# A change to a kernel

A Trainium2 kernel in raw Bass. Each change is traced through the code before it is run; then its result is given, and at the end why.

## The inputs

From the reference program:

~~~python
D_MODEL = 1024
BATCH = 1
SEQ = 256
DEPTH = 1
HEAD_DIM = 64
MIX_WIDTH = D_MODEL
A_WIDTH = D_MODEL // 4
A_HEADS = A_WIDTH // HEAD_DIM
A_DK = HEAD_DIM
A_DV = HEAD_DIM
B_WIDTH = D_MODEL // 2
B_BLOCKS = B_WIDTH // HEAD_DIM
B_CONV = 4
LRU_C = 8.0
C_WIDTH = MIX_WIDTH - A_WIDTH - B_WIDTH
C_HEADS = C_WIDTH // HEAD_DIM
C_DV = HEAD_DIM
C_DK = C_DV // 2
C_GATE_RANK = 16
C_GATE_NORM = 16.0
CHUNK = 64
D_FF = 2688
FFN_CONV = 3
EPS = 1e-6
F_FLOOR = 1e-20
IN_SIZES = (A_HEADS * A_DK, A_HEADS * A_DK, A_HEADS * A_DV, A_HEADS * A_DV,
            B_WIDTH, B_WIDTH,
            C_HEADS * C_DK, C_HEADS * C_DK, C_WIDTH, C_WIDTH, C_GATE_RANK)
IN_SPLITS = tuple(int(s) for s in np.cumsum(IN_SIZES)[:-1])
IN_COLS = int(sum(IN_SIZES))
DEPTH_2 = 2
BLK = 128
GRID_W = 64
WIN_HEADS = 4
WIN_KV_HEADS = 2
WINDOW = 128
MLA_HEADS = 4
MLA_Q_RANK = 256
MLA_KV_RANK = 128
MLA_NOPE = 64
MLA_ROPE = 32
MLA_V = 64
AX_HEADS = 4
AX_KV_HEADS = 2
DIFF_HEADS = 4
DIFF_QK = 32
def setup_inputs(seed=0):
    out = dict(first_inputs(seed))
    for name, value in second_inputs(seed + 1).items():
        if name != "x":
            out[name + "_2"] = value
    return out
def setup_inputs(seed=0):
    import zlib
    import numpy as np
    out = dict(_drawn_inputs(seed))
    spreads = {}
    factors = {'hgrn_norm': 3.765,
     'rg_b_a': 8.0,
     'rg_b_x': 4.866,
     'gla_b_gate': 4.128,
     'gla_norm': 3.719,
     'win_sink_2': 8.0,
     'mla_q_norm_2': 8.0,
     'mla_kv_norm_2': 8.0,
     'ax_q_norm_2': 8.0,
     'ax_k_norm_2': 8.0,
     'diff_subln_2': 8.0}
    for name, (base, spread) in spreads.items():
        noise = np.random.default_rng([zlib.crc32(name.encode()), seed]).standard_normal(out[name].shape)
        drawn = base * np.exp(spread * noise) if base else spread * noise
        out[name] = jnp.asarray(drawn.astype(out[name].dtype))
    for name, factor in factors.items():
        out[name] = (out[name] * factor).astype(out[name].dtype)
    return out
~~~

## The kernel

This version passes the check below. Parts that the changes do not touch are left out, as marked.

~~~python
from contextlib import ExitStack
import numpy as np
import concourse.bass as bass
from concourse import mybir
from concourse.alu_op_type import AluOpType as ALU
F32 = mybir.dt.float32
BF16 = mybir.dt.bfloat16
I32 = mybir.dt.int32
F32R = mybir.dt.float32r
ACT = mybir.ActivationFunctionType
X = mybir.AxisListType.X
P = 128
S = 256
M = S // P
D = 1024
KD = D // P
HALF = 512
HD = 64
A_Q, A_F, A_I, A_G, B_X, B_G, C_Q, C_K, C_V, C_G, C_LR = 0, 256, 512, 768, 1024, 1536, 2048, 2176, 2304, 2560, 2816
IN1 = 2832
LR_RANK = 16
DFF1 = 2688
FT1 = DFF1 // P
EPS1 = 1e-6
F_FLOOR = 1e-20
LEVELS = [1, 2, 4, 8, 16, 32, 64, 128]
CHUNK = 64
BANK_HEADS = [[(0, 0, 64, 0), (2, 0, 64, 1), (4, 0, 32, 2)],
# ... lines 29 to 31 left out
BANK_SLOT = [0, 3, 6, 7]
LAYERS = 2
IN2 = 2208
WIN_Q, WIN_K, WIN_V = 0, 256, 384
MLA_Q, MLA_KV, MLA_KR = 512, 768, 896
AX_Q, AX_V = 928, 1312
DF_Q, DF_K, DF_V = 1440, 1696, 1952
NOPE, ROPE = 64, 32
DFF2 = 2816
FT2 = DFF2 // P
EPS2 = 1e-5
ALPHA = float((2 * LAYERS) ** 0.25)
WCOLS = 256
# ... lines 45 to 55 left out
    def angles(pos, dim):
        inv = (np.float32(10000.0) ** (-np.arange(0, dim, 2, dtype=np.float32) / np.float32(dim))).astype(np.float32)
        a = pos.astype(np.float32)[:, None] * inv[None, :]
        return np.cos(a).astype(np.float32), np.sin(a).astype(np.float32)
# ... lines 60 to 63 left out
    rope = np.stack([cm, sm, cr, cc, sr, sc], 1)
# ... lines 65 to 76 left out
CONSTS = {"ident": (P, P), "win_bias": (P, M, 4, S), "dif_bias": (P, M, 4, S), "rope": (P, M, 6, 16),
          "masks": (P, 7, P), "keep": (P, 2, 3, S), "lam_init": (LAYERS, 2)}
class Counter:
    def __init__(self, nc, ctx, name):
        self.sem, self.n = ctx.enter_context(nc.semaphore(name)), 0
    def tick(self, ins, by=1):
        ins.then_inc(self.sem, by)
        self.n += by
        return (self, self.n)
def program(nc, A, C, out):
    ctx = ExitStack()
    with ctx:
        def sb(name, shape, dt=F32):
            return ctx.enter_context(nc.sbuf_tensor(name, shape, dt))
        pe, act, dve, pool, sp = nc.tensor, nc.scalar, nc.vector, nc.gpsimd, nc.sync
        bank = [ctx.enter_context(nc.psum_tensor(f"bank{i}", [P, HALF], F32)) for i in range(8)]
        counters = []
        def counter(name):
            counters.append(Counter(nc, ctx, name))
            return counters[-1]
        c_pe, c_act, c_dve, c_pool = (counter(n) for n in ("pe_steps", "act_steps", "dve_steps", "pool_steps"))
        c_gu = [counter(f"gate_up_loaded{i}") for i in range(2)]
        c_dn = [counter(f"down_loaded{i}") for i in range(2)]
        c_gu_hi = [counter(f"gate_up_hi{i}") for i in range(2)]
        c_dn_hi = [counter(f"down_hi{i}") for i in range(2)]
        c_gu_lo = [counter(f"gate_up_split{i}") for i in range(2)]
        c_dn_lo = [counter(f"down_split{i}") for i in range(2)]
        c_gate, c_up, c_down, c_conv, c_gelu, c_prod, c_ahi, c_alo = (counter(n) for n in (
            "gate_done", "up_done", "down_done", "conv_done", "nonlin_done", "product_done", "product_hi", "product_split"))
        c_par = counter("parameters_loaded")
        c_gain = counter("gains_loaded")
        c_gain2, c_row2, c_ln2 = counter("layer_gains_loaded"), counter("layer_rows_loaded"), counter("layer_ln_loaded")
        c_ident = counter("identity_loaded")
        c_uq = counter("mla_weights_loaded")
        c_row = counter("rows_loaded")
        c_lng = counter("ln_rows_loaded")
        c_out = counter("output_stored")
        def need(eng, *marks):
            best = {}
            for c, v in marks:
                best[id(c)] = (c, max(v, best.get(id(c), (c, 0))[1]))
            for c, v in best.values():
                if v > 0:
                    eng.wait_ge(c.sem, v)
        def did(eng, ins):
            return {id(pe): c_pe, id(act): c_act, id(dve): c_dve, id(pool): c_pool}[id(eng)].tick(ins)
        def fresh_counters():
            nc.all_engine_barrier()
            for c in counters:
                if c not in (c_gain, c_row, c_lng):
                    sp.sem_clear(c.sem)
                    c.n = 0
            nc.all_engine_barrier()
            ring_state.update(next=0, staged_free=[[], []], split_free=[[], []], dn_staged_free=[[], []], dn_split_free=[[], []])
            x_ok.clear()
        st_gu = [sb(f"st_gu{i}", [P, KD * WCOLS]) for i in range(2)]
        hi_gu = [sb(f"hi_gu{i}", [P, KD * WCOLS], F32R) for i in range(2)]
        lo_gu = [sb(f"lo_gu{i}", [P, KD * WCOLS], F32R) for i in range(2)]
        st_dn = [sb(f"st_dn{i}", [P, D]) for i in range(2)]
        hi_dn = [sb(f"hi_dn{i}", [P, D], F32R) for i in range(2)]
        lo_dn = [sb(f"lo_dn{i}", [P, D], F32R) for i in range(2)]
        x = sb("x", [P, M, D])
        n = sb("n", [P, M, D])
# ... lines 140 to 149 left out
        rows = sb("rows", [P, P])
# ... lines 151 to 153 left out
        lnT = sb("lnT", [P, 6, KD])
        gb = sb("gb", [P, 2, D])
# ... lines 156 to 164 left out
            def __init__(self):
                self.at = 0
# ... lines 167 to 178 left out
        def bc(ap, axis, count):
            shape = list(ap.shape)
            shape.insert(axis, count)
            return ap.unsqueeze(axis).to_broadcast(shape)
        def all_partitions(ap1d, width):
            return ap1d.rearrange("(a n) -> a n", a=1).to_broadcast([P, width])
        ring_state = {"next": 0, "staged_free": [[], []], "split_free": [[], []], "dn_staged_free": [[], []], "dn_split_free": [[], []]}
        def mm3(o, lhs, rhs, start, stop, **kw):
            pe.matmul(o, lhs[0], rhs[0], start=start, stop=False, **kw)
            pe.matmul(o, lhs[0], rhs[1], start=False, stop=False, **kw)
            return pe.matmul(o, lhs[1], rhs[0], start=False, stop=stop, **kw)
        def prepare(dram, width=WCOLS):
            i = ring_state["next"]
            ring_state["next"] = 1 - i
            need(sp, *ring_state["staged_free"][i])
            v = st_gu[i][:, :].rearrange("p (k n) -> p k n", k=KD)
            ld = c_gu[i].tick(sp.dma_start(v[:, :, 0:width], dram.rearrange("(k p) n -> p k n", p=P)), 16)
            hv = hi_gu[i][:, :].rearrange("p (k n) -> p k n", k=KD)
            lv = lo_gu[i][:, :].rearrange("p (k n) -> p k n", k=KD)
            need(act, ld, *ring_state["split_free"][i])
            h = c_gu_hi[i].tick(act.activation(hv[:, :, 0:width], v[:, :, 0:width], ACT.Copy))
            need(dve, h)
            lo = c_gu_lo[i].tick(dve.tensor_tensor(lv[:, :, 0:width], v[:, :, 0:width], hv[:, :, 0:width].bitcast(F32), ALU.subtract))
            ring_state["staged_free"][i] = [lo]
            return i, lo, width, hv, lv
        x_ok = []
        def transpose_tiles(src, gain, bias, src_done, extra=()):
            temps = [act32[:, 0, :], act32[:, 1, :], conv[:, 0, :], conv[:, 1, :]]
            freed = [list(extra) for _ in range(4)]
            tmp_free = [()] * 4
            full_ok, hi_ok = {}, {}
            def full(k):
                b = 4 + k % 4
                need(pe, *freed[k % 4], *(src_done if len(src_done) < 4 else src_done[2 * (k // 4):2 * (k // 4) + 2]))
                for m in range(M):
                    t = pe.transpose(bank[b][:, m * P:(m + 1) * P], src[:, m, k * P:(k + 1) * P], ident[:, :])
                full_ok[k] = t = did(pe, t)
                if bias:
                    e = (dve, act)[k % 2]
                    need(e, t, *tmp_free[k % 4])
                    if e is dve:
                        f = did(dve, dve.tensor_scalar(temps[k % 4], bank[b][:, 0:S], gain(k), bias(k), ALU.mult, ALU.add))
                    else:
                        f = did(act, act.activation(temps[k % 4], bank[b][:, 0:S], ACT.Identity, scale=gain(k), bias=bias(k)))
                    freed[k % 4] = [f]
                    full_ok[k] = f
            def high(k):
                ps = temps[k % 4] if bias else bank[4 + k % 4][:, 0:S]
                need(act, full_ok[k])
                hi = xTh[:, k, :]
                hi_ok[k] = did(act, act.activation(hi, ps, ACT.Copy, scale=gain(k)) if gain and not bias else act.activation(hi, ps, ACT.Copy))
            def low(k):
                ps = temps[k % 4] if bias else bank[4 + k % 4][:, 0:S]
                hi, lo = xTh[:, k, :].bitcast(F32), xTl[:, k, :]
                need(dve, hi_ok[k], full_ok[k])
                if gain and not bias:
                    d = dve.scalar_tensor_tensor(out=lo, in0=ps, scalar=gain(k), in1=hi, op0=ALU.mult, op1=ALU.subtract)
                else:
                    d = dve.tensor_tensor(lo, ps, hi, ALU.subtract)
                d = did(dve, d)
                if bias:
                    tmp_free[k % 4] = (d,)
                else:
                    freed[k % 4] = [d]
                return d
            for k in range(KD + 2):
                if k < KD:
                    full(k)
                if 1 <= k <= KD:
                    high(k - 1)
                if 2 <= k:
                    d = low(k - 2)
            return [d, hi_ok[KD - 1]]
        def norm(added, alpha, eps, centred, gain, bias, token_gain=None):
            nonlocal x_ok
            act.preload_act_table(ACT.Sqrt)
            if added:
                need(dve, *added, *x_ok)
            yd = []
            for m in range(M):
                if added:
                    for h in range(2):
                        xs = x[:, m, h * HALF:(h + 1) * HALF]
                        yd.append(did(dve, dve.scalar_tensor_tensor(out=xs, in0=xs, scalar=alpha, in1=bank[2 * m + h][:, :],
                                                                    op0=ALU.mult, op1=ALU.add)))
                for h in range(2):
                    need(dve, *yd[2 * m + h:2 * m + h + 1])
                    k = did(dve, dve.bn_stats(stats[:, m, h, :], x[:, m, h * HALF:(h + 1) * HALF]))
            for m in range(M):
                need(dve, k)
                did(dve, dve.bn_aggr(mv[:, m, :], stats[:, m, :, :].rearrange("p a b -> p (a b)")))
            k = (c_dve, c_dve.n)
            need(dve, k)
            if centred:
                k = did(dve, dve.tensor_scalar(ms[:, :], mv[:, :, 1], eps, None, ALU.add))
            else:
                k = did(dve, dve.tensor_tensor(ms[:, :], mv[:, :, 0], mv[:, :, 0], ALU.mult))
                need(dve, k)
                k = did(dve, dve.scalar_tensor_tensor(out=ms[:, :], in0=ms[:, :], scalar=eps, in1=mv[:, :, 1], op0=ALU.add, op1=ALU.add))
            need(act, k)
            k = did(act, act.activation(sd[:, :], ms[:, :], ACT.Sqrt))
            need(dve, k)
            k = did(dve, dve.reciprocal(rs[:, :], sd[:, :]))
            if centred:
                need(dve, k)
                k = did(dve, dve.scalar_tensor_tensor(out=nmr[:, :], in0=mv[:, :, 0], scalar=-1.0, in1=rs[:, :], op0=ALU.mult, op1=ALU.mult))
            need(act, k)
            need(dve, k)
            nd = []
            for q in range(2):
                qs_ = slice(q * HALF, (q + 1) * HALF)
                for m, e in enumerate((act, dve)):
                    if e is dve:
                        if centred:
                            i = dve.tensor_scalar(n[:, m, qs_], x[:, m, qs_], rs[:, m:m + 1], nmr[:, m:m + 1], ALU.mult, ALU.add)
                        else:
                            i = dve.tensor_scalar(n[:, m, qs_], x[:, m, qs_], rs[:, m:m + 1], None, ALU.mult)
                    elif centred:
                        i = act.activation(n[:, m, qs_], x[:, m, qs_], ACT.Identity, scale=rs[:, m:m + 1], bias=nmr[:, m:m + 1])
                    else:
                        i = act.activation(n[:, m, qs_], x[:, m, qs_], ACT.Copy, scale=rs[:, m:m + 1])
                    nd.append(did(e, i))
            done = transpose_tiles(n, gain, bias, nd)
            if token_gain:
                need(pool, token_gain, *nd)
                for m in range(M):
                    k = did(pool, pool.tensor_tensor(x[:, m, :], n[:, m, :], gb[:, 0, :], ALU.mult))
                    if bias:
                        need(pool, k)
                        k = did(pool, pool.tensor_tensor(x[:, m, :], x[:, m, :], gb[:, 1, :], ALU.add))
                x_ok = [k]
            return done
        def token_chunk(prepared, out_of, ready):
            slot, split, width, hv, lv = prepared
            need(pe, split, *ready)
            for m in range(M):
                ms_ = slice(m * P, (m + 1) * P)
                for k in range(KD):
                    i = mm3(out_of(m), (xTh[:, k, ms_], xTl[:, k, ms_]), (hv[:, k, 0:width], lv[:, k, 0:width]), k == 0, k == KD - 1)
            t = did(pe, i)
            ring_state["split_free"][slot] = [t]
            return t
        def out_product(w_dram, ahead, ready):
            chunks = list(ahead)
            for c in range(D // WCOLS):
                t = token_chunk(chunks[c], lambda m: bank[2 * m + c // 2][:, (c % 2) * WCOLS:(c % 2 + 1) * WCOLS], ready)
                if c + 2 < D // WCOLS:
                    chunks.append(prepare(w_dram[:, (c + 2) * WCOLS:(c + 3) * WCOLS]))
            return [t]
        def gu_view(buf, i):
            return buf[i][:, :].rearrange("p (w k n) -> p w k n", w=2, k=KD)
        def ffn_ahead(gate_w, up_w, down_w):
            ring_state["next"] = 0
            for t in range(2):
                need(sp, *ring_state["staged_free"][t])
                for w, dram in ((0, gate_w), (1, up_w)):
                    c_gu[t].tick(sp.dma_start(gu_view(st_gu, t)[:, w], dram(t).rearrange("(k p) n -> p k n", p=P)), 16)
                need(sp, *ring_state["dn_staged_free"][t])
                c_dn[t].tick(sp.dma_start(st_dn[t][:, :], down_w(t)), 16)
            for t in range(2):
                for loaded, hi_c, lo_c, staged, hi, lo, free in ((c_gu, c_gu_hi, c_gu_lo, st_gu, hi_gu, lo_gu, "split_free"),
                                                                 (c_dn, c_dn_hi, c_dn_lo, st_dn, hi_dn, lo_dn, "dn_split_free")):
                    need(act, (loaded[t], loaded[t].n), *ring_state[free][t])
                    h = hi_c[t].tick(act.activation(hi[t][:, :], staged[t][:, :], ACT.Copy))
                    need(dve, h)
                    lo_c[t].tick(dve.tensor_tensor(lo[t][:, :], staged[t][:, :], hi[t][:, :].bitcast(F32), ALU.subtract))
        def ffn(gate_w, up_w, down_w, tiles, ready, convolved):
            base = {id(c): c.n for c in counters}
            turns = -(-tiles // 2)
            def at(c, count):
                return base[id(c)] + count
            need(pe, *ready)
            for b in range(4):
                pe.matmul(bank[b][:, :], zeros[:, 0:P], zeros[:, :], start=True, stop=False, skip_group_check=True)
            need(dve, *ready)
            need(act, *ready)
            def split_next(it, t, which):
                if which == "gu":
                    act.wait_ge(c_gu[t].sem, at(c_gu[t], it * 32 + 32))
                    act.wait_ge(c_up.sem, at(c_up, it * 2 + t + 1))
                    act.activation(hi_gu[t][:, :], st_gu[t][:, :], ACT.Copy).then_inc(c_gu_hi[t].sem, 1)
                    dve.wait_ge(c_gu_hi[t].sem, at(c_gu_hi[t], it + 1))
                    dve.tensor_tensor(lo_gu[t][:, :], st_gu[t][:, :], hi_gu[t][:, :].bitcast(F32), ALU.subtract).then_inc(c_gu_lo[t].sem, 1)
                else:
                    act.wait_ge(c_dn[t].sem, at(c_dn[t], it * 16 + 16))
                    act.wait_ge(c_down.sem, at(c_down, it * 2 + t + 1))
                    act.activation(hi_dn[t][:, :], st_dn[t][:, :], ACT.Copy).then_inc(c_dn_hi[t].sem, 1)
                    dve.wait_ge(c_dn_hi[t].sem, at(c_dn_hi[t], it + 1))
                    dve.tensor_tensor(lo_dn[t][:, :], st_dn[t][:, :], hi_dn[t][:, :].bitcast(F32), ALU.subtract).then_inc(c_dn_lo[t].sem, 1)
            def turn(it, here, ahead):
                for t in range(ahead):
                    sp.wait_ge(c_gu_lo[t].sem, at(c_gu_lo[t], it))
                    for w, dram in ((0, gate_w), (1, up_w)):
                        sp.dma_start(gu_view(st_gu, t)[:, w], dram(it * 2 + (2 + t)).rearrange("(k p) n -> p k n", p=P)).then_inc(c_gu[t].sem, 16)
                for t in range(ahead):
                    sp.wait_ge(c_dn_lo[t].sem, at(c_dn_lo[t], it))
                    sp.dma_start(st_dn[t][:, :], down_w(it * 2 + (2 + t))).then_inc(c_dn[t].sem, 16)
                for t in range(here):
                    g, u = bank[4 + t], bank[6 + t]
                    hv, lv = gu_view(hi_gu, t), gu_view(lo_gu, t)
                    pe.wait_ge(c_gu_lo[t].sem, at(c_gu_lo[t], it))
                    for w, b, c in ((0, g, c_gate), (1, u, c_up)):
                        for k in range(KD):
# ... lines 382 to 384 left out
                    if convolved:
                        tap_at = (lambda tap: parc[:, tap, bass.ds(it * 2 + t, 1)])
                        act.activation(conv[:, t, :], g[:, 0:S], ACT.Identity, scale=tap_at(2), bias=tap_at(3)).then_inc(c_conv.sem, 1)
                        for tap in (1, 0):
                            lag = 2 - tap
# ... lines 390 to 401 left out
                    act.wait_ge(c_prod.sem, at(c_prod, it * 2 + t + 1))
                    act.activation(actTh[:, t, :], act32[:, t, :], ACT.Copy).then_inc(c_ahi.sem, 1)
                    dve.wait_ge(c_ahi.sem, at(c_ahi, it * 2 + t + 1))
                    dve.tensor_tensor(actTl[:, t, :], act32[:, t, :], actTh[:, t, :].bitcast(F32), ALU.subtract).then_inc(c_alo.sem, 1)
                    if t < ahead:
                        split_next(it, t, "gu")
                for t in range(here):
                    pe.wait_ge(c_alo.sem, at(c_alo, it * 2 + t + 1))
                    pe.wait_ge(c_dn_lo[t].sem, at(c_dn_lo[t], it))
                    for m in range(M):
                        for h in range(2):
# ... lines 413 to 425 left out
            for t in range(2):
                uses = (tiles + 1 - t) // 2 - 1
                for cs, per in ((c_gu, 32), (c_dn, 16), (c_gu_hi, 1), (c_dn_hi, 1), (c_gu_lo, 1), (c_dn_lo, 1)):
                    cs[t].n += per * uses
            for c, per in ((c_gate, 1), (c_up, 1), (c_down, 1), (c_gelu, 1), (c_prod, 1), (c_ahi, 1), (c_alo, 1), (c_conv, 3 if convolved else 0)):
                c.n += per * tiles
            for b in range(4):
                i = pe.matmul(bank[b][:, :], zeros[:, 0:P], zeros[:, :], start=False, stop=True, skip_group_check=True)
            t = did(pe, i)
            ring_state.update(next=0, staged_free=[[(c_gu_lo[i], c_gu_lo[i].n)] for i in range(2)], split_free=[[t], [t]],
                              dn_staged_free=[[(c_dn_lo[i], c_dn_lo[i].n)] for i in range(2)], dn_split_free=[[t], [t]])
            return [t]
        def layer(l):
            at = 0
            gv = {}
            for name, width in (("mla_q_norm_2", 256), ("mla_kv_norm_2", 128), ("ax_q_norm_2", 64), ("ax_k_norm_2", 64),
                                ("diff_subln_2", 64), ("win_sink_2", 4)):
                gv[name] = gains[:, at:at + width]
                c_gain2.tick(act.dma_start(gv[name], all_partitions(A[name][l], width)), 16)
                at += width
            gv["lam"] = gains[:, at:at + 128]
            c_gain2.tick(act.dma_start(gv["lam"], all_partitions(A["diff_lambda_2"][l].rearrange("a b -> (a b)"), 128)), 16)
            at += 128
            gv["init"] = gains[:, at:at + 2]
            gains_in = c_gain2.tick(act.dma_start(gv["init"], all_partitions(C["lam_init"][l], 2)), 16)
            c_row2.tick(act.dma_start(rows[0:24, :], A["ln_g_2"][l].rearrange("a (k p) -> (a k) p", p=P)), 16)
            rows_in = c_row2.tick(act.dma_start(rows[24:48, :], A["ln_b_2"][l].rearrange("a (k p) -> (a k) p", p=P)), 16)
            need(pe, rows_in)
            t = did(pe, pe.transpose(bank[4][:, 0:48], rows[0:48, :], ident[0:48, 0:48]))
            need(dve, t)
            ln_ok = did(dve, dve.tensor_copy(lnT[:, :, :].rearrange("p a b -> p (a b)"), bank[4][:, 0:48]))
            need(act, ln_ok)
            def ln_rows(i, free):
                need(sp, *free)
                c_ln2.tick(sp.dma_start(gb[:, 0, :], all_partitions(A["ln_g_2"][l, i], D)), 16)
                return c_ln2.tick(sp.dma_start(gb[:, 1, :], all_partitions(A["ln_b_2"][l, i], D)), 16)
            def swiglu_weights(i):
                wgu, wd = A["ffn_w_gu_2"][l, i], A["ffn_w_down_2"][l, i]
                return (lambda j: wgu[:, bass.ds(j * P, P)], lambda j: wgu[:, bass.ds(j * P + DFF2, P)],
                        lambda j: wd[bass.ds(j * P, P), :])
            gb_in = ln_rows(0, ())
            ffn_ahead(*swiglu_weights(0))
            summed = ffn(*swiglu_weights(0), FT2, [ln_ok], False)
            W2 = A["w_in_2"][l]
            starts = list(range(0, IN2, WCOLS))
            def w_in_chunk(c):
                return prepare(W2[:, starts[c]:min(starts[c] + WCOLS, IN2)], min(WCOLS, IN2 - starts[c]))
            prepared = [w_in_chunk(0), w_in_chunk(1)]
            done = norm(summed, ALPHA, EPS2, True, lambda k: lnT[:, 0, k:k + 1], lambda k: lnT[:, 3, k:k + 1], token_gain=gb_in)
            freed = [list(done), list(done)]
            chunk_ok = []
            for ci, c0 in enumerate(starts):
                width = min(WCOLS, IN2 - c0)
                b0 = 2 * (ci % 2)
                t = token_chunk(prepared[ci], lambda m: bank[b0 + m][:, 0:width], freed[ci % 2])
                need(dve, t)
                need(act, t)
                k1 = did(dve, dve.tensor_copy(proj[:, 0, c0:c0 + width], bank[b0][:, 0:width]))
                k2_ = did(act, act.activation(proj[:, 1, c0:c0 + width], bank[b0 + 1][:, 0:width], ACT.Copy))
                freed[ci % 2] = [k1, k2_]
                chunk_ok += [k1, k2_]
                if ci + 2 < len(starts):
                    prepared.append(w_in_chunk(ci + 2))
            W2o = A["w_out_2"][l]
            out_ahead = [prepare(W2o[:, c * WCOLS:(c + 1) * WCOLS]) for c in range(2)]
            wuq3 = st_dn[0][:, 0:768].rearrange("p (k n) -> p k n", k=2)
            wukv2 = st_dn[1][:, 0:HALF]
            need(sp, *ring_state["dn_staged_free"][0], *ring_state["dn_staged_free"][1])
            uq_in = c_uq.tick(sp.dma_start(wuq3, A["mla_w_uq_2"][l].rearrange("(k p) n -> p k n", p=P)), 16)
            ukv_in = c_uq.tick(sp.dma_start(wukv2, A["mla_w_ukv_2"][l]), 16)
            gb_in = ln_rows(1, x_ok)
            need(dve, gains_in)
            lp = gv["lam"].rearrange("p (a b) -> p a b", a=4)
            lsum, lexp, lam = small[:, 0, 0:2], small[:, 1, 0:2], small[:, 2, 0:1]
            k = did(dve, dve.tensor_tensor(sq2[:, 0:64].rearrange("p (a b) -> p a b", a=2), lp[:, 0:4:2, :], lp[:, 1:4:2, :], ALU.mult))
            need(dve, k)
            k = did(dve, dve.tensor_reduce(lsum, sq2[:, 0:64].rearrange("p (a b) -> p a b", a=2), X, ALU.add))
            need(act, k)
            k = did(act, act.activation(lexp, lsum, ACT.Exp))
            need(dve, k)
            k = did(dve, dve.tensor_tensor(lam, lexp[:, 0:1], lexp[:, 1:2], ALU.subtract))
            need(dve, k)
            lam_ok = did(dve, dve.tensor_tensor(lam, lam, gv["init"][:, 0:1], ALU.add))
            nsink = small[:, 3, 0:4]
            sink_ok = did(dve, dve.tensor_scalar(nsink, gv["win_sink_2"], -1.0, None, ALU.mult))
            mq = n[:, :, 0:384].rearrange("p m (h d) -> p m h d", d=96)
            mkk = n[:, :, 384:768].rearrange("p m (h d) -> p m h d", d=96)
            mv_ = n[:, :, 768:1024].rearrange("p m (h d) -> p m h d", d=HD)
            hr = hq[:, :, 8:16]
            mark = {}
            tr_free = {6: tuple(done), 7: tuple(done)}
            def sums_of_squares():
                need(act, *chunk_ok, gains_in)
                for m in range(M):
                    did(act, act.activation(cn[m][:, 0:256], proj[:, m, MLA_Q:MLA_Q + 256], ACT.Square, accum_out=hq[:, m, 0:1]))
                    k = did(act, act.activation(cn[m][:, 256:384], proj[:, m, MLA_KV:MLA_KV + 128], ACT.Square, accum_out=hq[:, m, 1:2]))
                mark["sq"] = k
                for m in range(M):
                    need(dve, (c_dve, c_dve.n))
                    k = did(dve, dve.tensor_tensor(sq2, proj[:, m, AX_Q:AX_Q + 384], proj[:, m, AX_Q:AX_Q + 384], ALU.mult))
                    need(dve, k)
                    k = did(dve, dve.tensor_reduce(hq[:, m, 2:8], sq2.rearrange("p (h d) -> p h d", d=HD), X, ALU.add))
            def rstd():
                need(dve, mark["sq"], (c_dve, c_dve.n))
                did(dve, dve.tensor_scalar(hr[:, :, 0:1], hq[:, :, 0:1], 1.0 / 256, EPS2, ALU.mult, ALU.add))
                did(dve, dve.tensor_scalar(hr[:, :, 1:2], hq[:, :, 1:2], 1.0 / 128, EPS2, ALU.mult, ALU.add))
                k = did(dve, dve.tensor_scalar(hr[:, :, 2:8], hq[:, :, 2:8], 1.0 / HD, EPS2, ALU.mult, ALU.add))
                need(act, k)
                mark["sd"] = did(act, act.activation(hr, hr, ACT.Sqrt))
            def latents():
                need(dve, mark["sd"])
                k = did(dve, dve.reciprocal(hr, hr))
                need(dve, k)
                for m in range(M):
                    did(dve, dve.scalar_tensor_tensor(out=cn[m][:, 0:256], in0=proj[:, m, MLA_Q:MLA_Q + 256], scalar=hr[:, m, 0:1],
                                                      in1=gv["mla_q_norm_2"], op0=ALU.mult, op1=ALU.mult))
                    mark["cn"] = did(dve, dve.scalar_tensor_tensor(out=cn[m][:, 256:384], in0=proj[:, m, MLA_KV:MLA_KV + 128],
                                                                   scalar=hr[:, m, 1:2], in1=gv["mla_kv_norm_2"], op0=ALU.mult, op1=ALU.mult))
            def axial_gains():
                need(pool, *chunk_ok, mark["cn"])
                for m in range(M):
                    axh = proj[:, m, AX_Q:AX_Q + 384].rearrange("p (h d) -> p h d", d=HD)
                    k = did(pool, pool.tensor_tensor(axh, axh, bc(hr[:, m, 2:8], 2, HD), ALU.mult))
                    need(pool, k)
                    did(pool, pool.tensor_tensor(axh[:, 0:4], axh[:, 0:4], bc(gv["ax_q_norm_2"], 1, 4), ALU.mult))
                    did(pool, pool.tensor_tensor(axh[:, 4:6], axh[:, 4:6], bc(gv["ax_k_norm_2"], 1, 2), ALU.mult))
# ... lines 552 to 783 left out
            need(dve, k)
            k = did(dve, dve.tensor_scalar(hq[:, :, 0:4], hq[:, :, 0:4], gv["init"][:, 1:2], None, ALU.mult))
            need(dve, k)
            for m in range(M):
                d3 = om[m][:, 768:1024].rearrange("p (h d) -> p h d", d=HD)
                k = did(dve, dve.tensor_tensor(d3, d3, bc(hq[:, m, 0:4], 2, HD), ALU.mult))
                need(dve, k)
                k = did(dve, dve.tensor_tensor(d3, d3, bc(gv["diff_subln_2"], 1, 4), ALU.mult))
            ct = transpose_tiles(gbo, None, None, [k], extra=(*tr_free[6], *tr_free[7]))
            summed = out_product(W2o, out_ahead, [*ct, *[z for d_ in (bank_s, bank_t) for v in d_.values() for z in v]])
            ffn_ahead(*swiglu_weights(1))
            done = norm(summed, ALPHA, EPS2, True, lambda k: lnT[:, 1, k:k + 1], lambda k: lnT[:, 4, k:k + 1], token_gain=gb_in)
            gb_in = ln_rows(2, x_ok)
            summed = ffn(*swiglu_weights(1), FT2, done, False)
            norm(summed, ALPHA, EPS2, True, lambda k: lnT[:, 2, k:k + 1], lambda k: lnT[:, 5, k:k + 1], token_gain=gb_in)
        def scatter_rows(dst_rows, at, dram1d, count):
            c_row.tick(pool.dma_start(dst_rows[at:at + count, :], dram1d.rearrange("(a n) -> a n", n=P)), 16)
        ident_in = c_ident.tick(sp.dma_start(ident[:, :], C["ident"]), 16)
        k0 = did(pool, pool.memset(zeros[:, :], 0.0))
        c = Carve()
        o_tok = n
# ... lines 805 to 818 left out
        PARS = [("norm_mix", 8), ("norm_ffn", 8), ("norm_final", 8), ("rg_b_a", 4), ("rg_b_x", 4), ("rg_lambda", 4),
                ("rg_conv_w", 16), ("rg_conv_b", 4), ("gla_b_gate", 1), ("hgrn_lower_bounds", 2)]
        off, at = {}, 0
# ... lines 822 to 830 left out
        rows_in = (c_row, c_row.n)
        def load_x(m):
            return c_out.tick(sp.dma_start(x[:, m, :], A["x"][0, m * P:(m + 1) * P, :]), 16)
# ... lines 834 to 845 left out
        par_ok = did(dve, dve.tensor_copy(parc[:, :, :].rearrange("p a b -> p (a b)"), bank[0][:, P:P + 4 * FT1]))
        def col(name, i=0, count=1):
            return par1[:, off[name] + i:off[name] + i + count]
        need(act, par_ok)
# ... lines 850 to 853 left out
        W = A["w_in"][0]
        prepared = [prepare(W[:, A_Q:A_Q + 256]), prepare(W[:, A_F:A_F + 256])]
        hT_ok = norm([], 1.0, EPS1, False, lambda k: col("norm_mix", k), None)
# ... lines 857 to 877 left out
        def xp(b):
            return xpv[:, b // 2, b % 2, :]
# ... lines 880 to 895 left out
        t_freed = {}
        def t_block(chunk, c0, width, b, evacuate):
            slot, split, _, hv, lv = chunk
            need(pe, split)
# ... lines 900 to 906 left out
            return t, e
        def copy_by(eng, dst, scale=None):
            def go(src, t):
                need(eng, t)
                if eng is dve:
                    return did(dve, dve.tensor_copy(dst, src) if scale is None else dve.tensor_scalar(dst, src, scale, None, ALU.mult))
                return did(act, act.activation(dst, src, ACT.Copy) if scale is None else act.activation(dst, src, ACT.Copy, scale=scale))
            return go
# ... lines 915 to 925 left out
        prepared = [prepare(W[:, c0:c0 + WCOLS]) for c0 in rest[0:2]]
# ... lines 927 to 1029 left out
        rg_ok = did(dve, dve.tensor_tensor(xTl[:, 2:6, :], gi, xTh[:, 2:6, :].bitcast(F32), ALU.subtract))
# ... lines 1031 to 1125 left out
        for j, dst in enumerate((0, 1, 6, 7)):
# ... lines 1127 to 1129 left out
            t = did(pe, i)
            need(act, t)
            k = did(act, act.activation(xTh[:, dst, :], bank[b][:, 0:S], ACT.Copy))
            need(dve, k)
            k = did(dve, dve.tensor_tensor(xTl[:, dst, :], bank[b][:, 0:S], xTh[:, dst, :].bitcast(F32), ALU.subtract))
        summed = out_product(A["w_out"][0], out_ahead, [k, rg_ok])
        need(pool, rg_ok)
        g_in = c_lng.tick(pool.dma_start(gb[:, 0, :], all_partitions(A["norm_final"], D)), 16)
        Wg, Wv, Wd = A["ffn_w_gate"][0], A["ffn_w_val"][0], A["ffn_w_down"][0]
        geglu = (lambda j: Wg[:, bass.ds(j * P, P)], lambda j: Wv[:, bass.ds(j * P, P)], lambda j: Wd[bass.ds(j * P, P), :])
        ffn_ahead(*geglu)
        hT_ok = norm(summed, 1.0, EPS1, False, lambda k: col("norm_ffn", k), None)
        summed = ffn(*geglu, FT1, hT_ok, True)
        norm(summed, 1.0, EPS1, False, lambda k: col("norm_final", k), None, token_gain=g_in)
        c2 = Carve()
        win_bias, dif_bias = c2(M, 4, S), c2(M, 4, S)
        rope = c2(M, 6 * 16)
        qT, kT = c2(4, S), c2(4, S)
        qT2, kT2 = c2(4, S), c2(4, S)
        cT = c2(3, S)
# ... lines 1150 to 1152 left out
        sq2 = c2(384)
        cn = [t_[:, :, :].rearrange("p a b -> p (a b)")[:, 0:384] for t_ in (conv, nonlin)]
        rt = act32[:, :, :].rearrange("p a b -> p (a b)")[:, 0:384].rearrange("p (a b c) -> p a b c", a=M, b=2)
        gains = c2(256 + 128 + 64 + 64 + 64 + 4 + 128 + 2)
        hq = c2(M, 16)
        SCALE_A, SCALE_B, SCALE_C, SCALE_D = HD ** -0.5, (NOPE + ROPE) ** -0.5, HD ** -0.5, 32 ** -0.5
        fresh_counters()
        sp.dma_start(win_bias, C["win_bias"]).then_inc(c_par.sem, 16)
        sp.dma_start(dif_bias, C["dif_bias"]).then_inc(c_par.sem, 16)
        sp.dma_start(rope, C["rope"].rearrange("p m a b -> p m (a b)")).then_inc(c_par.sem, 16)
        sp.wait_ge(c_par.sem, 48)
        with nc.Fori(0, LAYERS) as l:
            fresh_counters()
            layer(l)
        c_out.n = 0
        fresh_counters()
        for m in range(M):
            t = c_out.tick(sp.dma_start(out[0, m * P:(m + 1) * P, :], x[:, m, :]), 16)
        need(sp, t)
_INS = ["x", "norm_mix", "w_in", "hgrn_lower_bounds", "hgrn_norm", "rg_conv_w", "rg_conv_b", "rg_w_a", "rg_b_a", "rg_w_x",
        "rg_b_x", "rg_lambda", "gla_w_gate_up", "gla_b_gate", "gla_norm", "w_out", "norm_ffn", "ffn_w_gate", "ffn_w_val",
        "ffn_conv_w", "ffn_conv_b", "ffn_w_down", "norm_final", "w_in_2", "win_sink_2", "mla_q_norm_2", "mla_w_uq_2",
        "mla_kv_norm_2", "mla_w_ukv_2", "ax_q_norm_2", "ax_k_norm_2", "diff_lambda_2", "diff_subln_2", "w_out_2",
        "ffn_w_gu_2", "ffn_w_down_2", "ln_g_2", "ln_b_2"]
def kernel(**inputs):
    import numpy as _np
    import concourse.bacc as _bacc
    from concourse.bass_utils import run_bass_kernel_spmd as _run
    nc = _bacc.Bacc("TRN2", target_bir_lowering=False, num_devices=1)
    arrays, aps, consts = {}, {}, {}
    for name in _INS:
        a = _np.ascontiguousarray(inputs[name])
        arrays[f"in_{name}"] = a
        aps[name] = nc.dram_tensor(f"in_{name}", a.shape, mybir.dt.from_np(a.dtype), kind="ExternalInput").ap()
    for name, a in constants().items():
        arrays[f"const_{name}"] = a
        consts[name] = nc.dram_tensor(f"const_{name}", a.shape, mybir.dt.from_np(a.dtype), kind="ExternalInput").ap()
    out = nc.dram_tensor("out", (1, S, D), F32, kind="ExternalOutput").ap()
# ... lines 1191 to 1194 left out
~~~

## The check

Each version is built for the chip and then run in the instruction-level simulator with its race detector on. The run must end, and the outputs must be finite and agree with the reference within bounds. A version can fail by a data race, a semaphore race, a deadlock, NaN or inf, wrong values, a read of memory that it has not written, or a refusal by the build. The simulator fills memory that was never written with NaN and refuses most reads of bytes that still belong to an earlier tile.

## Change 1, to the kernel above

~~~diff
--- before.py
+++ after.py
@@ -120,12 +120,18 @@
                     eng.wait_ge(c.sem, v)
         def did(eng, ins):
             return {id(pe): c_pe, id(act): c_act, id(dve): c_dve, id(pool): c_pool}[id(eng)].tick(ins)
+        in_flight = []
         def fresh_counters():
+            need(sp, *in_flight)
+            in_flight.clear()
             nc.all_engine_barrier()
             for c in counters:
                 if c not in (c_gain, c_row, c_lng):
                     sp.sem_clear(c.sem)
                     c.n = 0
+            for c in (*c_gu_lo, *c_dn_lo):
+                sp.sem_inc(c.sem, 1)
+                c.n = 1
             nc.all_engine_barrier()
             ring_state.update(next=0, staged_free=[[], []], split_free=[[], []], dn_staged_free=[[], []], dn_split_free=[[], []])
             x_ok.clear()
@@ -187,7 +193,7 @@
             pe.matmul(o, lhs[0], rhs[0], start=start, stop=False, **kw)
             pe.matmul(o, lhs[0], rhs[1], start=False, stop=False, **kw)
             return pe.matmul(o, lhs[1], rhs[0], start=False, stop=stop, **kw)
-        def prepare(dram, width=WCOLS):
+        def prepare(dram, width=WCOLS, low_by=dve):
             i = ring_state["next"]
             ring_state["next"] = 1 - i
             need(sp, *ring_state["staged_free"][i])
@@ -197,8 +203,8 @@
             lv = lo_gu[i][:, :].rearrange("p (k n) -> p k n", k=KD)
             need(act, ld, *ring_state["split_free"][i])
             h = c_gu_hi[i].tick(act.activation(hv[:, :, 0:width], v[:, :, 0:width], ACT.Copy))
-            need(dve, h)
-            lo = c_gu_lo[i].tick(dve.tensor_tensor(lv[:, :, 0:width], v[:, :, 0:width], hv[:, :, 0:width].bitcast(F32), ALU.subtract))
+            need(low_by, h)
+            lo = c_gu_lo[i].tick(low_by.tensor_tensor(lv[:, :, 0:width], v[:, :, 0:width], hv[:, :, 0:width].bitcast(F32), ALU.subtract))
             ring_state["staged_free"][i] = [lo]
             return i, lo, width, hv, lv
         x_ok = []
@@ -250,7 +256,6 @@
                     d = low(k - 2)
             return [d, hi_ok[KD - 1]]
         def norm(added, alpha, eps, centred, gain, bias, token_gain=None):
-            nonlocal x_ok
             act.preload_act_table(ACT.Sqrt)
             if added:
                 need(dve, *added, *x_ok)
@@ -300,14 +305,16 @@
                     nd.append(did(e, i))
             done = transpose_tiles(n, gain, bias, nd)
             if token_gain:
-                need(pool, token_gain, *nd)
-                for m in range(M):
-                    k = did(pool, pool.tensor_tensor(x[:, m, :], n[:, m, :], gb[:, 0, :], ALU.mult))
-                    if bias:
-                        need(pool, k)
-                        k = did(pool, pool.tensor_tensor(x[:, m, :], x[:, m, :], gb[:, 1, :], ALU.add))
-                x_ok = [k]
+                update_x(token_gain, *nd)
             return done
+        def update_x(*ready):
+            nonlocal x_ok
+            need(pool, *ready)
+            for m in range(M):
+                k = did(pool, pool.tensor_tensor(x[:, m, :], n[:, m, :], gb[:, 0, :], ALU.mult))
+                need(pool, k)
+                k = did(pool, pool.tensor_tensor(x[:, m, :], x[:, m, :], gb[:, 1, :], ALU.add))
+            x_ok = [k]
         def token_chunk(prepared, out_of, ready):
             slot, split, width, hv, lv = prepared
             need(pe, split, *ready)
@@ -327,21 +334,33 @@
             return [t]
         def gu_view(buf, i):
             return buf[i][:, :].rearrange("p (w k n) -> p w k n", w=2, k=KD)
-        def ffn_ahead(gate_w, up_w, down_w):
+        def ffn_loads(gate_w, up_w, down_w):
             ring_state["next"] = 0
             for t in range(2):
                 need(sp, *ring_state["staged_free"][t])
                 for w, dram in ((0, gate_w), (1, up_w)):
                     c_gu[t].tick(sp.dma_start(gu_view(st_gu, t)[:, w], dram(t).rearrange("(k p) n -> p k n", p=P)), 16)
+            for t in range(2):
                 need(sp, *ring_state["dn_staged_free"][t])
                 c_dn[t].tick(sp.dma_start(st_dn[t][:, :], down_w(t)), 16)
+        def first_high(t, gu):
+            loaded, hi_c, staged, hi, free = (c_gu, c_gu_hi, st_gu, hi_gu, "split_free") if gu else (c_dn, c_dn_hi, st_dn, hi_dn, "dn_split_free")
+            need(act, (loaded[t], loaded[t].n), *ring_state[free][t])
+            hi_c[t].tick(act.activation(hi[t][:, :], staged[t][:, :], ACT.Copy))
+        def first_low(eng, t, gu):
+            hi_c, lo_c, staged, hi, lo = (c_gu_hi, c_gu_lo, st_gu, hi_gu, lo_gu) if gu else (c_dn_hi, c_dn_lo, st_dn, hi_dn, lo_dn)
+            need(eng, (hi_c[t], hi_c[t].n))
+            lo_c[t].tick(eng.tensor_tensor(lo[t][:, :], staged[t][:, :], hi[t][:, :].bitcast(F32), ALU.subtract))
+        def ffn_ahead(*weights):
+            ffn_loads(*weights)
             for t in range(2):
-                for loaded, hi_c, lo_c, staged, hi, lo, free in ((c_gu, c_gu_hi, c_gu_lo, st_gu, hi_gu, lo_gu, "split_free"),
-                                                                 (c_dn, c_dn_hi, c_dn_lo, st_dn, hi_dn, lo_dn, "dn_split_free")):
-                    need(act, (loaded[t], loaded[t].n), *ring_state[free][t])
-                    h = hi_c[t].tick(act.activation(hi[t][:, :], staged[t][:, :], ACT.Copy))
-                    need(dve, h)
-                    lo_c[t].tick(dve.tensor_tensor(lo[t][:, :], staged[t][:, :], hi[t][:, :].bitcast(F32), ALU.subtract))
+                first_high(t, True)
+                first_low(pool, t, True)
+            first_high(0, False)
+        def ffn_ahead_rest():
+            first_low(dve, 0, False)
+            first_high(1, False)
+            first_low(dve, 1, False)
         def ffn(gate_w, up_w, down_w, tiles, ready, convolved):
             base = {id(c): c.n for c in counters}
             turns = -(-tiles // 2)
@@ -435,22 +454,21 @@
             ring_state.update(next=0, staged_free=[[(c_gu_lo[i], c_gu_lo[i].n)] for i in range(2)], split_free=[[t], [t]],
                               dn_staged_free=[[(c_dn_lo[i], c_dn_lo[i].n)] for i in range(2)], dn_split_free=[[t], [t]])
             return [t]
-        def layer(l):
-            at = 0
-            gv = {}
+        def layer_vectors(l):
             for name, width in (("mla_q_norm_2", 256), ("mla_kv_norm_2", 128), ("ax_q_norm_2", 64), ("ax_k_norm_2", 64),
                                 ("diff_subln_2", 64), ("win_sink_2", 4)):
-                gv[name] = gains[:, at:at + width]
-                c_gain2.tick(act.dma_start(gv[name], all_partitions(A[name][l], width)), 16)
-                at += width
-            gv["lam"] = gains[:, at:at + 128]
-            c_gain2.tick(act.dma_start(gv["lam"], all_partitions(A["diff_lambda_2"][l].rearrange("a b -> (a b)"), 128)), 16)
-            at += 128
-            gv["init"] = gains[:, at:at + 2]
-            gains_in = c_gain2.tick(act.dma_start(gv["init"], all_partitions(C["lam_init"][l], 2)), 16)
-            c_row2.tick(act.dma_start(rows[0:24, :], A["ln_g_2"][l].rearrange("a (k p) -> (a k) p", p=P)), 16)
-            rows_in = c_row2.tick(act.dma_start(rows[24:48, :], A["ln_b_2"][l].rearrange("a (k p) -> (a k) p", p=P)), 16)
-            need(pe, rows_in)
+                c_gain2.tick(sp.dma_start(gv[name], all_partitions(A[name][l], width)), 16)
+            c_gain2.tick(sp.dma_start(gv["lam"], all_partitions(A["diff_lambda_2"][l].rearrange("a b -> (a b)"), 128)), 16)
+            c_gain2.tick(sp.dma_start(gv["init"], all_partitions(C["lam_init"][l], 2)), 16)
+            c_row2.tick(sp.dma_start(rows[0:24, :], A["ln_g_2"][l].rearrange("a (k p) -> (a k) p", p=P)), 16)
+            c_row2.tick(sp.dma_start(rows[24:48, :], A["ln_b_2"][l].rearrange("a (k p) -> (a k) p", p=P)), 16)
+            in_flight.extend([(c_gain2, c_gain2.n), (c_row2, c_row2.n)])
+        def swiglu_weights(l, i):
+            wgu, wd = A["ffn_w_gu_2"][l, i], A["ffn_w_down_2"][l, i]
+            return (lambda j: wgu[:, bass.ds(j * P, P)], lambda j: wgu[:, bass.ds(j * P + DFF2, P)],
+                    lambda j: wd[bass.ds(j * P, P), :])
+        def layer(l):
+            update_x()
             t = did(pe, pe.transpose(bank[4][:, 0:48], rows[0:48, :], ident[0:48, 0:48]))
             need(dve, t)
             ln_ok = did(dve, dve.tensor_copy(lnT[:, :, :].rearrange("p a b -> p (a b)"), bank[4][:, 0:48]))
@@ -459,18 +477,13 @@
                 need(sp, *free)
                 c_ln2.tick(sp.dma_start(gb[:, 0, :], all_partitions(A["ln_g_2"][l, i], D)), 16)
                 return c_ln2.tick(sp.dma_start(gb[:, 1, :], all_partitions(A["ln_b_2"][l, i], D)), 16)
-            def swiglu_weights(i):
-                wgu, wd = A["ffn_w_gu_2"][l, i], A["ffn_w_down_2"][l, i]
-                return (lambda j: wgu[:, bass.ds(j * P, P)], lambda j: wgu[:, bass.ds(j * P + DFF2, P)],
-                        lambda j: wd[bass.ds(j * P, P), :])
-            gb_in = ln_rows(0, ())
-            ffn_ahead(*swiglu_weights(0))
-            summed = ffn(*swiglu_weights(0), FT2, [ln_ok], False)
+            gb_in = ln_rows(0, x_ok)
+            summed = ffn(*swiglu_weights(l, 0), FT2, [ln_ok], False)
             W2 = A["w_in_2"][l]
             starts = list(range(0, IN2, WCOLS))
-            def w_in_chunk(c):
-                return prepare(W2[:, starts[c]:min(starts[c] + WCOLS, IN2)], min(WCOLS, IN2 - starts[c]))
-            prepared = [w_in_chunk(0), w_in_chunk(1)]
+            def w_in_chunk(c, **kw):
+                return prepare(W2[:, starts[c]:min(starts[c] + WCOLS, IN2)], min(WCOLS, IN2 - starts[c]), **kw)
+            prepared = [w_in_chunk(0, low_by=pool), w_in_chunk(1, low_by=pool)]
             done = norm(summed, ALPHA, EPS2, True, lambda k: lnT[:, 0, k:k + 1], lambda k: lnT[:, 3, k:k + 1], token_gain=gb_in)
             freed = [list(done), list(done)]
             chunk_ok = []
@@ -494,7 +507,6 @@
             uq_in = c_uq.tick(sp.dma_start(wuq3, A["mla_w_uq_2"][l].rearrange("(k p) n -> p k n", p=P)), 16)
             ukv_in = c_uq.tick(sp.dma_start(wukv2, A["mla_w_ukv_2"][l]), 16)
             gb_in = ln_rows(1, x_ok)
-            need(dve, gains_in)
             lp = gv["lam"].rearrange("p (a b) -> p a b", a=4)
             lsum, lexp, lam = small[:, 0, 0:2], small[:, 1, 0:2], small[:, 2, 0:1]
             k = did(dve, dve.tensor_tensor(sq2[:, 0:64].rearrange("p (a b) -> p a b", a=2), lp[:, 0:4:2, :], lp[:, 1:4:2, :], ALU.mult))
@@ -515,7 +527,7 @@
             mark = {}
             tr_free = {6: tuple(done), 7: tuple(done)}
             def sums_of_squares():
-                need(act, *chunk_ok, gains_in)
+                need(act, *chunk_ok)
                 for m in range(M):
                     did(act, act.activation(cn[m][:, 0:256], proj[:, m, MLA_Q:MLA_Q + 256], ACT.Square, accum_out=hq[:, m, 0:1]))
                     k = did(act, act.activation(cn[m][:, 256:384], proj[:, m, MLA_KV:MLA_KV + 128], ACT.Square, accum_out=hq[:, m, 1:2]))
@@ -791,11 +803,16 @@
                 k = did(dve, dve.tensor_tensor(d3, d3, bc(gv["diff_subln_2"], 1, 4), ALU.mult))
             ct = transpose_tiles(gbo, None, None, [k], extra=(*tr_free[6], *tr_free[7]))
             summed = out_product(W2o, out_ahead, [*ct, *[z for d_ in (bank_s, bank_t) for v in d_.values() for z in v]])
-            ffn_ahead(*swiglu_weights(1))
+            ffn_ahead(*swiglu_weights(l, 1))
             done = norm(summed, ALPHA, EPS2, True, lambda k: lnT[:, 1, k:k + 1], lambda k: lnT[:, 4, k:k + 1], token_gain=gb_in)
-            gb_in = ln_rows(2, x_ok)
-            summed = ffn(*swiglu_weights(1), FT2, done, False)
-            norm(summed, ALPHA, EPS2, True, lambda k: lnT[:, 2, k:k + 1], lambda k: lnT[:, 5, k:k + 1], token_gain=gb_in)
+            ffn_ahead_rest()
+            need(sp, *ct)
+            layer_vectors((l + 1) % LAYERS)
+            in_flight.append(ln_rows(2, x_ok))
+            summed = ffn(*swiglu_weights(l, 1), FT2, done, False)
+            ffn_ahead(*swiglu_weights((l + 1) % LAYERS, 0))
+            norm(summed, ALPHA, EPS2, True, lambda k: lnT[:, 2, k:k + 1], lambda k: lnT[:, 5, k:k + 1])
+            ffn_ahead_rest()
         def scatter_rows(dst_rows, at, dram1d, count):
             c_row.tick(pool.dma_start(dst_rows[at:at + count, :], dram1d.rearrange("(a n) -> a n", n=P)), 16)
         ident_in = c_ident.tick(sp.dma_start(ident[:, :], C["ident"]), 16)
@@ -1133,14 +1150,6 @@
             need(dve, k)
             k = did(dve, dve.tensor_tensor(xTl[:, dst, :], bank[b][:, 0:S], xTh[:, dst, :].bitcast(F32), ALU.subtract))
         summed = out_product(A["w_out"][0], out_ahead, [k, rg_ok])
-        need(pool, rg_ok)
-        g_in = c_lng.tick(pool.dma_start(gb[:, 0, :], all_partitions(A["norm_final"], D)), 16)
-        Wg, Wv, Wd = A["ffn_w_gate"][0], A["ffn_w_val"][0], A["ffn_w_down"][0]
-        geglu = (lambda j: Wg[:, bass.ds(j * P, P)], lambda j: Wv[:, bass.ds(j * P, P)], lambda j: Wd[bass.ds(j * P, P), :])
-        ffn_ahead(*geglu)
-        hT_ok = norm(summed, 1.0, EPS1, False, lambda k: col("norm_ffn", k), None)
-        summed = ffn(*geglu, FT1, hT_ok, True)
-        norm(summed, 1.0, EPS1, False, lambda k: col("norm_final", k), None, token_gain=g_in)
         c2 = Carve()
         win_bias, dif_bias = c2(M, 4, S), c2(M, 4, S)
         rope = c2(M, 6 * 16)
@@ -1156,19 +1165,43 @@
         gains = c2(256 + 128 + 64 + 64 + 64 + 4 + 128 + 2)
         hq = c2(M, 16)
         SCALE_A, SCALE_B, SCALE_C, SCALE_D = HD ** -0.5, (NOPE + ROPE) ** -0.5, HD ** -0.5, 32 ** -0.5
-        fresh_counters()
-        sp.dma_start(win_bias, C["win_bias"]).then_inc(c_par.sem, 16)
-        sp.dma_start(dif_bias, C["dif_bias"]).then_inc(c_par.sem, 16)
-        sp.dma_start(rope, C["rope"].rearrange("p m a b -> p m (a b)")).then_inc(c_par.sem, 16)
-        sp.wait_ge(c_par.sem, 48)
+        gv, at = {}, 0
+        for name, width in (("mla_q_norm_2", 256), ("mla_kv_norm_2", 128), ("ax_q_norm_2", 64), ("ax_k_norm_2", 64),
+                            ("diff_subln_2", 64), ("win_sink_2", 4), ("lam", 128), ("init", 2)):
+            gv[name] = gains[:, at:at + width]
+            at += width
+        Wg, Wv, Wd = A["ffn_w_gate"][0], A["ffn_w_val"][0], A["ffn_w_down"][0]
+        geglu = (lambda j: Wg[:, bass.ds(j * P, P)], lambda j: Wv[:, bass.ds(j * P, P)], lambda j: Wd[bass.ds(j * P, P), :])
+        ffn_ahead(*geglu)
+        hT_ok = norm(summed, 1.0, EPS1, False, lambda k: col("norm_ffn", k), None)
+        ffn_ahead_rest()
+        need(pool, *hT_ok)
+        zb = did(pool, pool.memset(gb[:, 1, :], 0.0))
+        need(sp, *hT_ok)
+        c_par.tick(sp.dma_start(win_bias, C["win_bias"]), 16)
+        c_par.tick(sp.dma_start(dif_bias, C["dif_bias"]), 16)
+        c_par.tick(sp.dma_start(rope, C["rope"].rearrange("p m a b -> p m (a b)")), 16)
+        in_flight.append(c_par.tick(sp.dma_start(gb[:, 0, :], all_partitions(A["norm_final"], D)), 16))
+        layer_vectors(0)
+        summed = ffn(*geglu, FT1, hT_ok, True)
+        ffn_ahead(*swiglu_weights(0, 0))
+        norm(summed, 1.0, EPS1, False, lambda k: col("norm_final", k), None)
+        ffn_ahead_rest()
         with nc.Fori(0, LAYERS) as l:
             fresh_counters()
             layer(l)
-        c_out.n = 0
-        fresh_counters()
+        gb_in, n_ok = (c_ln2, c_ln2.n), [(c_act, c_act.n), (c_dve, c_dve.n)]
         for m in range(M):
-            t = c_out.tick(sp.dma_start(out[0, m * P:(m + 1) * P, :], x[:, m, :]), 16)
-        need(sp, t)
+            for h in range(2):
+                e = pool if (m, h) == (1, 1) else dve
+                part = (slice(None), m, slice(h * HALF, (h + 1) * HALF))
+                need(e, gb_in, *n_ok)
+                k = did(e, e.tensor_tensor(x[part], n[part], gb[:, 0, h * HALF:(h + 1) * HALF], ALU.mult))
+                need(e, k)
+                k = did(e, e.tensor_tensor(x[part], x[part], gb[:, 1, h * HALF:(h + 1) * HALF], ALU.add))
+                need(sp, k)
+                t = c_out.tick(sp.dma_start(out[0, m * P:(m + 1) * P, h * HALF:(h + 1) * HALF], x[part]), 16)
+        need(sp, t, *in_flight)
 _INS = ["x", "norm_mix", "w_in", "hgrn_lower_bounds", "hgrn_norm", "rg_conv_w", "rg_conv_b", "rg_w_a", "rg_b_a", "rg_w_x",
         "rg_b_x", "rg_lambda", "gla_w_gate_up", "gla_b_gate", "gla_norm", "w_out", "norm_ffn", "ffn_w_gate", "ffn_w_val",
         "ffn_conv_w", "ffn_conv_b", "ffn_w_down", "norm_final", "w_in_2", "win_sink_2", "mla_q_norm_2", "mla_w_uq_2",
~~~

### Trace

1. Hunks in order.
- `fresh_counters`: SP waits `in_flight`; after the clears, `sp.sem_inc` sets `c_gu_lo[0..1]`, `c_dn_lo[0..1]` to 1.
- `prepare`: the low split may run on pool.
- `norm` / `update_x`: the x update moves out and always adds `gb[:, 1, :]`.
- `ffn_ahead` is split into `ffn_loads`, `first_high`, `first_low`, `ffn_ahead_rest`; gu lows on pool, dn lows on DVE.
- `layer_vectors`: gains and `rows` loads move from ACT to SP; `need(pe, rows_in)` and both `gains_in` waits go.
- `layer`: starts with `update_x()`; `ln_rows(0, x_ok)`; first `ffn_ahead` removed; next layer's loads issued at the end.
- Prologue: `c2` constants, `gb` and `layer_vectors(0)` loaded during the geglu `ffn`; pool memset of `gb[:, 1, :]`.
- Epilogue: `c_out.n = 0` and `fresh_counters()` removed; final x update on DVE and pool, four stores on `c_out`.

2. The `sem_inc` to 1. In `ffn`, `base` of `c_gu_lo[t]` is now 1, and `pe.wait_ge(c_gu_lo[t].sem, at(c_gu_lo[t], it))` gives 1 at it=0, 2 at it=1. The old code had base 1 from its `ffn_ahead` tick. The pre-split finishes before the barrier, so the 1 is true. `c_gu[t]` has base 0: `it * 32 + 32` = 32 at it=0, met by the two loads of turn 0. With FT2 = 22, uses = 10 for both t, so `c_gu[t].n` = 320 after the first ffn, matching it=9: 9·32+32 = 320. The clear and the increment are both sequencer operations on SP between the two barriers. The counts agree.

3. Mixed incrementers on `c_gu_lo[i]`. After ffn 1 the count is 11 (DVE). `prepare(..., low_by=pool)` takes it to 12. Its load waits `staged_free` = (c_gu_lo, 11), then ACT, then pool, so the pool tick follows DVE's tick to 11. The next `prepare` on slot i loads after `staged_free[i] = [lo]` (12), so DVE's tick to 13 follows pool's. In `ffn_ahead`, `need(sp, *ring_state["staged_free"][t])` chains the same way. In the next ffn, SP waits `at(c_gu_lo[t], 0)`, which includes pool's tick. Every wait has one possible increment.

4. WAR on `lo_gu` from pool. `first_high` has `need(act, ..., *ring_state[free][t])`, the last PE reader, and `first_low` waits on the hi tick. Pool is ordered behind PE. Pool touches only SBUF; its output is F32R, and the Trainium skill does not say whether GpSimd may write that dtype. This stays an open build risk, not a finding.

5. `ffn_ahead_rest` and `st_dn`. In mid-layer, `wuq3`/`wukv2` live in `st_dn`. Their readers (`up_projections`) are left out. In the old order the gu[0] wait on `staged_free[0]`, which derives from `out_product` chunks, preceded the dn load on SP; in the new order both gu waits precede it, so SP waits at least as much. `first_low(dve, 0, False)` waits `(c_dn_hi[0], n)`; `first_high(1, False)` waits `c_dn[1]` and `dn_split_free[1]`. No cycle: none of these depend on later DVE work.

6. `gb` and `gbo`. `gbo` is defined in lines left out; the old `need(pool, rg_ok)` suggests `gb` has a second use in the prologue. The new writers wait `hT_ok`, marks from `norm` after `need(dve, *added)` on `summed`, whose matmuls waited `[k, rg_ok]`. So both the memset and the `norm_final` load follow `rg_ok`. The memset writes row 1, the DMA row 0: disjoint. `update_x` at trip 0 reads both after the barrier, and `c_par` at its final count sits in `in_flight`. At trip 1, `ln_rows(2, x_ok)` is in `in_flight`.

7. The loop is traced once. `fresh_counters()` inside `Fori` emits waits with the prologue's numbers: `c_par` ≥ its count (at least 4·16 = 64), `c_gain2` ≥ 8·16 = 128, `c_row2` ≥ 32. Then `in_flight.clear()`, and every counter outside `(c_gain, c_row, c_lng)` is cleared, `c_par` among them.

8. Trip l=0: `c_par` reaches 64 or more, `c_gain2` 128, `c_row2` 32; SP passes, barrier, clears. `c_par` is now 0.

9. Trip l=1 runs the same instructions. `c_gain2` gets 128 from `layer_vectors((l + 1) % LAYERS)`, `c_row2` gets 32: met. Does anything raise `c_par` in the body? The printed ticks of `c_par` are the four prologue DMAs, outside the loop. In the passing code `c_par` served only the constants before the loop, waited by `sp.wait_ge(c_par.sem, 48)` outside it. Body lines 552 to 783 are left out, but the layer's own loads use `c_gain2`, `c_row2`, `c_ln2`, `c_uq`, and the diff adds no `c_par` tick inside. So at the top of trip 1 SP executes `wait_ge(c_par.sem, ≥64)` with the semaphore at 0 and no increment pending. SP never reaches `nc.all_engine_barrier()`, and the other four engines wait there.

10. Is `Fori` a real loop? The diff passes `(l + 1) % LAYERS` as an index, and the passing code resets semaphores each trip and resets `c_out.n` by hand, which fits a body emitted once. Step 9 rests on that. It also means the `ln_rows(2)` mark, appended after tracing, is not waited at the loop top; `update_x()` of trip 1, which reads `gb`, lies beyond the stuck wait.

11. Anything earlier than trip 1? `layer_vectors(0)` writes `rows` after `need(sp, *hT_ok)`; the prologue's transpose of `rows` precedes `par_ok`, which `norm` uses through `col`. `gains`, `win_bias`, `rope` are carved by `c2` over scratch used by the first mixer; `hT_ok` follows `summed`, which follows `k` and `rg_ok`. `Carve` is left out, so overlap with ffn buffers cannot be formed. In trip 0, `need(sp, *ct)` covers DVE's last read of `gv["diff_subln_2"]`, since `ct` derives from `[k]`. Pool's `axial_gains` reads of `gv` feed attention through left-out lines. `update_x()` reads `n` on pool at layer start; `norm` rewrites `n` only after `need(dve, *added, *x_ok)`, and ACT follows DVE's `k`. In `update_x`, m=1's multiply and m=0's add touch different x halves.

12. `(l + 1) % LAYERS` on a loop register as a DRAM index is new; whether the builder lowers it is not shown. A refusal would come first but is not supported by printed lines.

13. Epilogue. `c_out.n` is not reset by hand, but `fresh_counters` in the traced body sets it to 0; four stores give 64. `c_ln2` counts 3·32 = 96 per trip. These would hold, though they are never reached.

14. Weighing. Possible and unproven: build refusal (steps 4, 12), an unseen overlap in the carved area (step 11). Certain on every schedule: the `c_par` wait at the start of the second trip after its clear (step 9). The forecast is a hang at the second trip's `fresh_counters`.

Verdict before the run: it deadlocks (chance of passing: 4 in 100).

### Result

The version deadlocked.

~~~text
DeadlockException: Deadlock detected!
simulate(): machine quiescent with 5 timeline(s) still parked — deadlock:
  The program has branches, so an instruction said to be still to come may never run.
  Core 0: SP is stuck at I-2696 (EventSemaphore): parameters_loaded (Sem124) is 0 and must be >= 96. Everything found on this core that adds to it has run; SP I-1932 (DMACopy, kernel.py:1184) is the last in program order.
  Core 0: ACT is stuck at I-2699 (EventSemaphore): barrier_Pool_Activation_PE_DVE_SP_release (Sem97) is 0 and must be >= 1. PL I-2708 (EventSemaphore) adds 4 on each pass of its loop, and PL is stuck in that loop at I-2707; 1 more instruction would add to it.
  Core 0: PE is stuck at I-2701 (EventSemaphore, just before kernel.py:472): barrier_Pool_Activation_PE_DVE_SP_release (Sem97) is 0 and must be >= 1. PL I-2708 (EventSemaphore) adds 4 on each pass of its loop, and PL is stuck in that loop at I-2707; 1 more instruction would add to it.
  Core 0: PL is stuck at I-2707 (EventSemaphore): barrier_Pool_Activation_PE_DVE_SP_gather (Sem96) is 3 and must be >= 4. SP I-2704 (Drain, just before kernel.py:130) adds 1 on each pass of its loop, and SP is stuck in that loop at I-2696; 7 more instructions would add to it.
  Core 0: DVE is stuck at I-2703 (EventSemaphore, just before kernel.py:474): barrier_Pool_Activation_PE_DVE_SP_release (Sem97) is 0 and must be >= 1. PL I-2708 (EventSemaphore) adds 4 on each pass of its loop, and PL is stuck in that loop at I-2707; 1 more instruction would add to it.
~~~

## Trying a fix

Step 9 found it: SP I-2696 is its `c_par` wait, with `parameters_loaded` at 0 against 96, and the four barrier waits follow. The marks must be waited before the loop and at each body end, which also waits for step 10's unwaited `ln_rows(2, x_ok)`.

~~~diff
--- before.py
+++ after.py
@@ -123,5 +123,4 @@
         in_flight = []
         def fresh_counters():
-            need(sp, *in_flight)
             in_flight.clear()
             nc.all_engine_barrier()
@@ -814,4 +813,5 @@
             norm(summed, ALPHA, EPS2, True, lambda k: lnT[:, 2, k:k + 1], lambda k: lnT[:, 5, k:k + 1])
             ffn_ahead_rest()
+            need(sp, *in_flight)
         def scatter_rows(dst_rows, at, dram1d, count):
             c_row.tick(pool.dma_start(dst_rows[at:at + count, :], dram1d.rearrange("(a n) -> a n", n=P)), 16)
@@ -1188,4 +1188,5 @@
         norm(summed, 1.0, EPS1, False, lambda k: col("norm_final", k), None)
         ffn_ahead_rest()
+        need(sp, *in_flight)
         with nc.Fori(0, LAYERS) as l:
             fresh_counters()
~~~

The `c_par` wait runs once, before any clear. Each body end waits `c_gain2` 128, `c_row2` 32 and `c_ln2` 96, all raised in that trip, so SP reaches the barrier with nothing in flight. The last waits in the epilogue repeat counts that no clear follows. No space changes. The remaining risk is a race or wrong value in the second trip or in left-out carved areas, which the hang could have hidden; a pass is likelier. Chance of passing: 82 in 100.

The patched version passed the check.

The run confirms that moving the wait ends the hang, though the patched version was not run on a chip. It cures the fault. "nothing in flight" holds only for the `in_flight` marks: loads of the last `ffn_ahead` may still run when SP reaches the barrier, and ACT's waits in `first_high` order them before the barrier opens. No run tested the body-end wait for `ln_rows(2, x_ok)` alone. "must be waited" is too strong: the `c_gain2` and `c_row2` waits could have stayed at the loop head. No part of the change is given up; the epilogue's `*in_flight` waits only repeat ones already met.

## Why change 1 failed

The rule comes from the code and the message: the loop body is emitted once, so its waits keep the numbers held when it was traced and run on every pass. Before the change, `sp.wait_ge(c_par.sem, 48)` stood outside the loop, and pool waited on the last gain rows inside `norm`. A chip would hang likewise, since a wait on a cleared semaphore that nothing increments cannot end.

The trace in hindsight. Step 9 decided it, with the real cause. Two sentences mislead. Step 6 offers `ln_rows(2, x_ok)` being in `in_flight` as the order for trip 1's read of `gb`, but that mark is appended after the loop-top wait was emitted, and in the failing version only the epilogue waits on it, through `gb_in` and the final `need(sp, t, *in_flight)`. Step 10 says rightly that the loop top does not. Step 7's "at least 4·16 = 64" holds: the other 32 of the message's count come from left-out lines before the loop. The change did not add them, so step 9's sentence on the passing code is wrong in having all that `c_par` served waited by `sp.wait_ge(c_par.sem, 48)`; its conclusion does not need it. Steps 9 and 10 rested on left-out body lines and an inference that `Fori` emits its body once; the message confirms that inference and that nothing further raises `c_par`. The build accepted pool's F32R output and `(l + 1) % LAYERS` (steps 4, 12). Steps 5, 6 and 11 rested on left-out lines; the patched version keeps those accesses and passes. In the failing version nothing waits for the mark of step 10's `ln_rows(2, x_ok)` before trip 1's `update_x()`; the patched version waits for it at the end of `layer`.

To carry over. When a wait built from Python-side marks is placed inside a `Fori` body that also clears semaphores, check that on every pass each waited semaphore is raised to that count after the last clear that precedes the wait. Code before the loop can do this only until the first clear in the body; after that the body itself must. Also check that the work behind marks appended later in the body is ordered before the next pass's clear and before its readers.
